# A change to a kernel

A Trainium2 kernel in raw Bass. Each change is traced through the code before it is run; then its result is given, and at the end why.

## The inputs

From the reference program:

~~~python
D_MODEL = 1024
BATCH = 1
SEQ = 256
DEPTH = 1
HEAD_DIM = 64
N_NSA_HEADS = 8
N_NSA_KV = 2
NSA_REP = N_NSA_HEADS // N_NSA_KV
N_FOX_HEADS = 4
N_SB_HEADS = 4
D_NSA = N_NSA_HEADS * HEAD_DIM
D_FOX = N_FOX_HEADS * HEAD_DIM
D_SB = N_SB_HEADS * HEAD_DIM
D_MIX = D_NSA + D_FOX + D_SB
N_NSA_BRANCH = 3
CMP_LEN = 32
CMP_STRIDE = 16
CMP_HIDDEN = 128
SEL_LEN = 64
SEL_TOPK = 16
WINDOW = 512
Q_BLOCK = 128
N_EXPERTS = 32
TOP_K = 4
D_EXPERT = D_MODEL
SWIGLU_LIMIT = 7.0
SWIGLU_ALPHA = 1.702
MOE_BLOCK = 256
DEEPNORM_ALPHA = (2 * DEPTH) ** 0.25
DEEPNORM_BETA = (8 * DEPTH) ** -0.25
LN_EPS = 1e-5
RMS_EPS = 1e-6
NEG_INF = -1e30
FORGET_BIAS_INIT = 3.0
COL_NSA_Q = D_NSA
COL_NSA_KV = N_NSA_BRANCH * 2 * N_NSA_KV * HEAD_DIM
COL_NSA_GATE = N_NSA_BRANCH * N_NSA_HEADS
COL_FOX_QKV = 3 * D_FOX
COL_FOX_F = N_FOX_HEADS
COL_SB_QKV = 3 * D_SB
OFF_NSA_KV = COL_NSA_Q
OFF_NSA_GATE = OFF_NSA_KV + COL_NSA_KV
OFF_FOX_QKV = OFF_NSA_GATE + COL_NSA_GATE
F32 = jnp.float32
~~~

The reference program's inputs, by name, type and shape:

~~~text
x: float32 [1, 256, 1024]
w_in: float32 [1, 1024, 2844]
b_in: float32 [1, 2844]
cmp_pos_k: float32 [1, 32, 64]
cmp_pos_v: float32 [1, 32, 64]
cmp_w1_k: float32 [1, 2048, 128]
cmp_w2_k: float32 [1, 128, 64]
cmp_w1_v: float32 [1, 2048, 128]
cmp_w2_v: float32 [1, 128, 64]
g_out: float32 [1, 1024]
w_out: float32 [1, 1024, 1024]
ln1_g: float32 [1, 1024]
ln1_b: float32 [1, 1024]
router_w: float32 [1, 1024, 32]
router_b: float32 [1, 32]
w_gate_up: float32 [1, 32, 1024, 2048]
b_gate_up: float32 [1, 32, 2048]
w_down: float32 [1, 32, 1024, 1024]
b_down: float32 [1, 32, 1024]
ln2_g: float32 [1, 1024]
ln2_b: float32 [1, 1024]
~~~

## The kernel

This version passes the check below. Parts that the changes do not touch are left out, as marked.

~~~python
from contextlib import ExitStack
import concourse.bass as bass
from concourse import mybir
ALU = mybir.AluOpType
ACT = mybir.ActivationFunctionType
AX = mybir.AxisListType
F32 = mybir.dt.float32
BF16 = mybir.dt.bfloat16
U32 = mybir.dt.uint32
I32 = mybir.dt.int32
P = 128
TOKENS = 256
TB = TOKENS // P
D = 1024
KT = D // P
DH = 64
CMP_LEN, CMP_STRIDE, CMP_BLOCKS = 32, 16, 16
N_EXPERTS = 32
# ... lines 19 to 23 left out
MAX_EXTRA = (TOKENS - SLOTS) // XSLOTS
# ... lines 25 to 42 left out
def hybrid_layer(nc, x, w_in, b_in, pos_k, pos_v, w1_k, w2_k, w1_v, w2_v, g_out, w_out, ln1_g, ln1_b,
                 router_w, router_b, w_gu, b_gu, w_dn, b_dn, ln2_g, ln2_b, out):
    with ExitStack() as ctx:
        def sb(name, cols, dt=F32):
            return ctx.enter_context(nc.sbuf_tensor(name, [P, cols], dt))
# ... lines 48 to 69 left out
            def take(cols, **shape):
                a = region[:, at[0]:at[0] + cols]
                at[0] += cols
                if shape:
                    names = " ".join(shape)
                    a = a.rearrange(f"p ({names}) -> p {names}", **shape)
                return a
            return take
        X = sb("X", TB * D)
        x_sb = X[:, :].rearrange("p (b d) -> p b d", b=TB)
        S1 = sb("S1", KT * TOKENS)
        oT = S1[:, :].rearrange("p (k t) -> p k t", k=KT)
        bgu = S1[:, :]
        S2 = sb("S2", 6656)
        take = carver(S2[:, :])
        x1T = take(KT * TOKENS, k=KT, t=TOKENS)
        xT = x1T
        y = take(TB * D, b=TB, d=D)
        lng = take(D)
        lnb = take(D)
        rw = take(KT * N_EXPERTS, k=KT, e=N_EXPERTS)
        take = carver(S2[:, KT * TOKENS:])
        alibi = take(8 * 384, h=8, k=384)
        causal = take(384)
        dist = take(384)
        take = carver(S2[:, :])
        xg = take(KT * 2 * SLOTS, k=KT, s=2 * SLOTS)
# ... lines 97 to 103 left out
        xgx = yx[:, 0:KT * XSLOTS].rearrange("p (j q s) -> p j q s", j=2, q=4)
        xrows = yx[:, KT * XSLOTS:2 * KT * XSLOTS]
# ... lines 106 to 112 left out
        yf = S2[:, 0:TB * D].rearrange("p (b d) -> p b d", b=TB)
        take = carver(reg_a)
        fg, fb = take(D), take(D)
        x_plain = take(TB * D, b=TB, d=D)
# ... lines 117 to 123 stand in the diff
        pidx = take(SLOTS)
        posm = take(EXPERTS_PADDED * TB, e=EXPERTS_PADDED, b=TB)
        wts = take(EXPERTS_PADDED * TB, e=EXPERTS_PADDED, b=TB)
        lg = take(TB * N_EXPERTS, b=TB, e=N_EXPERTS)
        msk = take(TB * N_EXPERTS, b=TB, e=N_EXPERTS)
        m8 = take(TB * 8, b=TB, e=8)
        oh4 = take(TB * 4 * N_EXPERTS, b=TB, e=N_EXPERTS, k=4)
        st = take(TB * 12 + 4 * TB)
        rb = take(N_EXPERTS)
# ... lines 133 to 136 left out
        curx = take(2)
        xw = take(2)
        ecnt = take(2)
# ... lines 140 to 145 stand in the diff
        take = carver(reg_b)
        QUARTER = GU // GU_CHUNKS
        qn = take(4 * TOKENS, r=4, t=TOKENS)
# ... lines 149 to 153 left out
        take = carver(reg_b[:, QUARTER:])
# ... lines 155 to 162 left out
        neg_ge = take(P)
        take_b = take
        take = carver(reg_b[:, QUARTER:QUARTER + 4096])
# ... lines 166 to 171 stand in the diff
        hidT = take(64)
        take = carver(reg_b[:, kv2_at:QUARTER])
        VCZ = take(512, h=8, d=DH)
# ... lines 175 to 177 left out
        take = carver(S2[:, 5888:])
# ... lines 179 to 185 left out
        take = carver(reg_a[:, 0:GU // 2])
# ... lines 187 to 190 left out
        sp = [take(768) for _ in range(2)]
        zm = [take(768) for _ in range(2)]
        lfb = WB[:, GU + lfb_at:GU + lfb_at + TB * 4 * P].rearrange("p (b h q) -> p b h q", b=TB, h=4)
        lgT = S2[:, 6400:6656].rearrange("p (b t) -> p b t", b=TB)
        take = take_b
# ... lines 196 to 210 left out
        ones1 = take(1)
        PB = [ctx.enter_context(nc.psum_tensor(f"PB{i}", [P, 512], F32)) for i in range(8)]
        names = """x_in smalls rows_ld rows_ps bv_ld w1ld wo_ld wo2_ld ln_ld ln2_ld bdn_ld bgu_ld cst zer xt_ps xt_sb proj
# ... lines 214 to 220 stand in the diff
        s_win = [sem(f"s_win{i}") for i in range(len(W_IN_GROUPS))]
        s_gul = [[sem(f"s_gul{e}{c}") for c in range(GU_CHUNKS)] for e in range(2)]
# ... lines 223 to 249 left out
        NSA = 8
        op_order = [(0, b, h) for b in range(TB) for h in range(2)] + \
# ... lines 252 to 257 stand in the diff
        def need(eng, what):
            n, v = ready[what]
# ... lines 260 to 262 left out
            def link(ins):
                n[0] += 1
                ins.then_inc(s[name], 1)
                eng.wait_ge(s[name], n[0])
            return link
        @block.sync
        def _(sp_):
            sp = sp_
            sp.dma_start(x_sb, x[0].rearrange("(b p) d -> p b d", p=P)).then_inc(s["x_in"], 16)
            w_v = w_in[0].rearrange("(k p) n -> p k n", p=P)
            for dst, src in ((rows[0:16, :], pos_k[0].rearrange("(j a) d -> j (a d)", a=2)),
# ... lines 274 to 282 left out
                sp.dma_start(dst, src).then_inc(s["rows_ld"], 16)
            for i, (a, b) in enumerate(W_IN_GROUPS):
                sp.dma_start(w_in_g[i], w_v[:, :, a:b]).then_inc(s_win[i], 16)
                if i == 2:
                    for kv, w in enumerate((w1_k, w1_v)):
                        sp.dma_start(w1[kv], w[0].rearrange("(j p) n -> p j n", p=P)).then_inc(s["w1ld"], 16)
                if i == 0:
                    for c, n, at, _ in toks.values():
                        sp.dma_start(bV[:, at:at + n], b_in[0:1, c:c + n].broadcast_to([P, n])).then_inc(s["bv_ld"], 16)
            gu_v = w_gu[0].rearrange("e (h p m) n -> e p h m n", p=P, h=2)
            dn_v = w_dn[0].rearrange("e (h p m) n -> e p h m n", p=P, h=2)
            def load_gu(i, par, c):
                kk = KT // GU_CHUNKS
                src = gu_v[2 * i + par] if isinstance(i, int) else gu_v[bass.ds(2 * i + par, 1)].rearrange("e p h m n -> (e p) h m n")
                sp.dma_start(gu_slot[par][:, kk * c:kk * c + kk, :], src[:, c // 2, 2 * (c % 2):2 * (c % 2) + 2, :]).then_inc(s_gul[par][c], 16)
            def load_dn(i, par, c):
                kk = KT // DN_CHUNKS
                src = dn_v[2 * i + par] if isinstance(i, int) else dn_v[bass.ds(2 * i + par, 1)].rearrange("e p h m n -> (e p) h m n")
                sp.dma_start(dn_slot[:, kk * c:kk * c + kk, :], src[:, c // 2, 2 * (c % 2):2 * (c % 2) + 2, :]).then_inc(s_dnl[par][c], 16)
            def count_extra_blocks(e):
                n = sp.value_load(nx[0:1, e:e + 1] if isinstance(e, int) else nx[0:1, bass.ds(e, 1)], min_val=0, max_val=MAX_EXTRA)
# ... lines 304 to 309 stand in the diff
            sp.wait_ge(s["proj"], outputs.index("vf.1") + 1)
            for g in range(2):
                sp.dma_start(wo_sb[64 * g:64 * g + 64, 0:4, :],
                             w_out[0, 256 * g:256 * g + 256, :].rearrange("(r p) n -> p r n", p=DH)).then_inc(s["wo_ld"], 16)
            sp.wait_ge(s["proj"], len(outputs))
            sp.wait_ge(s["fb_ps"], 1)
# ... lines 316 to 325 stand in the diff
            sp.wait_ge(s["pv"], NU + 2)
            sp.wait_ge(s["oscaled"], 8)
# ... lines 328 to 338 left out
            def next_gu(i, par):
                for c in range(GU_CHUNKS):
                    xc = use_by_extra_blocks(c)
                    sp.wait_ge(s["guc"], i * (2 * GU_CHUNKS) + (par * GU_CHUNKS + c + 1))
                    sp.wait_ge(s["xguc"], xc)
                    load_gu(i + 1, par, c)
            def next_dn(i, par):
                for c in range(DN_CHUNKS):
                    xc = use_by_extra_blocks(c)
                    sp.wait_ge(s["dn_used"], i * (2 * DN_CHUNKS) + (par * DN_CHUNKS + c + 1))
                    sp.wait_ge(s["xdnc"], xc)
# ... lines 350 to 363 left out
            sp.wait_ge(s["xguc"], use_by_extra_blocks(GU_CHUNKS - 1))
            for t, src in ((fg, ln2_g), (fb, ln2_b)):
                sp.dma_start(t, src[0:1, :].broadcast_to([P, D])).then_inc(s["ln2_ld"], 16)
# ... lines 367 to 373 left out
        def _(pool):
# ... lines 375 to 427 left out
            for j in range(2):
                pool.wait_ge(s["zcp"], j + 1)
# ... lines 430 to 435 stand in the diff
                    .then_inc(s["rms_p"], 1)
            def reciprocal_deviation(n):
                pool.wait_ge(s["lnstat"], n + 1)
                o = 24 + 4 * (n % 2)
# ... lines 440 to 445 stand in the diff
        def _(act):
            link = chain(act, "a_self")
            for dst, src in ((w2sb[:, 0:DH], w2_k[0]), (w2sb[:, DH:2 * DH], w2_v[0]),
                             (rb, router_b[0:1, :].broadcast_to([P, N_EXPERTS]))):
                act.dma_start(dst, src).then_inc(s["smalls"], 16)
            for b in (1, 3):
                act.wait_ge(s["xt_ps"], b + 1)
                act.activation(xT[:, 2 * b:2 * b + 2, :].rearrange("p k t -> p (k t)"), PB[b][:, :], ACT.Copy)\
# ... lines 454 to 456 left out
            def bias_copy(dst, src, name, p0, p1):
                return act.activation(dst, src, ACT.Identity, bias=cols[p0:p1, bcol[name]:bcol[name] + 1])
# ... lines 459 to 478 left out
            act.activation(gs, gs, ACT.Exp, scale=-1.0).then_inc(s["g_exp"], 1)
# ... lines 480 to 488 left out
            def pta(u):
# ... lines 490 to 492 left out
                act.activation(PT[u % 2][:, 0:384], PB[4][:, 0:384], ACT.Copy).then_inc(s["pta"], 1)
            def squares(i):
# ... lines 495 to 503 left out
                act.activation(oT[:, i, :], ps, ACT.Copy, scale=cols[:, G_OUT_COL + i:G_OUT_COL + i + 1]).then_inc(s["oscaled"], 1)
            for t in range(NSA + 3):
                if t < NSA:
                    exps(t)
                if t == 1:
                    act.wait_ge(s["pct"], 1)
                    act.activation(PcT, PB[5][:, 0:256], ACT.Copy).then_inc(s["pct_sb"], 1)
# ... lines 511 to 521 left out
            act.wait_ge(s["ttr"], NSA)
            act.activation(y[:, 0, :], x_sb[:, 0, :], ACT.Copy, scale=ALPHA)
            act.activation(y[:, 1, :], x_sb[:, 1, :], ACT.Copy, scale=ALPHA).then_inc(s["xa"], 1)
            for j in range(2):
                act.wait_ge(s["zcp"], j + 1)
                link(act.activation(sp[j], zc[j], ACT.Abs))
                link(act.activation(sp[j], sp[j], ACT.Exp, scale=-1.0))
                if j == 0:
                    exps(NSA)
            for j in range(2):
                act.activation(sp[j], sp[j], ACT.Ln, bias=1.0).then_inc(s["sps"], 1)
            exps(NSA + 1)
            pta(NSA)
            for j in range(2):
                act.wait_ge(s["arg"], j + 1)
                act.activation(zm[j], zm[j], ACT.Exp).then_inc(s["aexp"], 1)
                if j == 0:
                    squares(4)
                    pta(NSA + 1)
            for i in (5, 6, 7):
                squares(i)
# ... lines 543 to 557 stand in the diff
            for b in range(TB):
                act.wait_ge(s["ract"], b + 1)
                act.activation(lg[:, b, :], lg[:, b, :], ACT.Exp).then_inc(s["rsum"], 1)
            def slots_to_sbuf(h, bank, n):
                act.wait_ge(s["ga"], n)
                act.activation(xg[:, 4 * h:4 * h + 4, :].rearrange("p k s -> p (k s)"), PB[bank][:, :], ACT.Copy)\
# ... lines 564 to 568 left out
            def extra_slots():
# ... lines 570 to 572 left out
                act.activation(xrows, PB[4][:, 0:256], ACT.Copy).then_inc(s["xgs"], 1)
                act.wait_ge(s["xgt"], xc)
                act.activation(yx[:, 0:KT * XSLOTS], PB[4][:, 256:512], ACT.Copy).then_inc(s["xxg"], 1)
# ... lines 576 to 586 left out
            def extra_outputs():
                act.wait_ge(s["xdnc"], act.snap(act.snap(xcount, min_val=0, max_val=96) * 4 + DN_CHUNKS, min_val=1, max_val=4 * 97))
                act.activation(yx, PB[6][:, :], ACT.Copy).then_inc(s["xyd"], 1)
# ... lines 590 to 601 left out
            def expert_output(e, n):
                act.wait_ge(s["dn_used"], n * DN_CHUNKS)
                act.activation(ysb[64 * e:64 * e + 64, 1, :], PB[7][64:128, :], ACT.Copy).then_inc(s["ysb_ok"], 1)
# ... lines 605 to 614 left out
            act.wait_ge(s["wt_ps"], 1)
            act.activation(CT[:, 0, :], PB[1][:, 0:P], ACT.Copy).then_inc(s["ysb_ok"], 1)
# ... lines 617 to 634 left out
            for b in range(TB):
                for h in range(2):
                    c = slice(512 * h, 512 * h + 512)
                    act.activation(x_plain[:, b, c].rearrange("p (q m) -> p q m", q=P),
                                   x_sb[:, b, c].rearrange("p (m q) -> p q m", q=P), ACT.Copy, scale=ALPHA)\
                       .then_inc(s["xa"], 1)
            act.wait_ge(s["ct"], PAIRS + 1)
            act.activation(CT_last[:, :, :].rearrange("p b t -> p (b t)"), PB[6][:, 0:256], ACT.Copy).then_inc(s["ct_sb"], 1)
# ... lines 643 to 646 left out
            act.activation(y_last[64:128, :], PB[7][64:128, :], ACT.Copy).then_inc(s["ysb_ok"], 1)
        @block.tensor
        def _(pe):
            mm_, tr = pe.matmul, pe.transpose
            def every_fourth(a, m):
                return a.rearrange("p (q m) -> p m q", m=4)[:, m, :]
            def mm(o, l, r, start, stop):
                return mm_(o, l, r, start=start, stop=stop, skip_group_check=True)
# ... lines 655 to 663 left out
            tr(PB[7][:, 0:N_ROWS], rows[0:N_ROWS, :], ident[0:N_ROWS, 0:N_ROWS]).then_inc(s["rows_ps"], 1)
            pe.wait_ge(s["xt_sb"], 4)
            def stay_busy(bank, n):
                for _ in range(n):
                    mm(bank[:, 0:2 * P], ident, before, True, True)
            def project(n):
# ... lines 670 to 673 left out
                if n >= NL:
                    pe.wait_ge(s[("pta", "ptb")[n - NL]], NSA)
# ... lines 676 to 706 left out
            tr(PB[5][:, 0:64], hx[0:64, :], ident[0:64, 0:64]).then_inc(s["hidt"], 1)
            project(9)
            pe.wait_ge(s["hidt_sb"], 1)
            pe.wait_ge(s["smalls"], 48)
# ... lines 711 to 735 left out
            def transposes(u):
                pe.wait_ge(s["scaled"], u + 1)
                l = L[u % 3]
                for h in range(2):
                    if u >= 1:
                        pe.wait_ge(s["pta" if h == 0 else "ptb"], u)
# ... lines 742 to 747 left out
                    tr(PB[4 + h][:, 256:384], l[:, 384 + 256 * h:512 + 256 * h], ident).then_inc(s["pts"], 1)
            def values(u):
# ... lines 750 to 754 left out
                pe.wait_ge(s["pta"], u + 1)
                pe.wait_ge(s["ptb"], u + 1)
# ... lines 757 to 765 left out
            def gate_sums():
                pe.wait_ge(s["logf"], 1)
                pe.wait_ge(s["tables"], 11)
                pe.wait_ge(s["ttr"], NSA)
# ... lines 770 to 815 left out
                    ins = mm(o[:, P:256], V[:, 1, c:c + DH], zm[j][:, 512 + P * h:512 + P * h + P], False, True)
                ins.then_inc(s["pv"], 1)
            def group_squares(g):
                pe.wait_ge(s["ssq_acc"], (3, 4, 5)[g])
                if g > 0:
                    pe.wait_ge(s["rms_in"], g)
                for b in range(TB):
                    mm(PB[0][:, 2 * g + b:2 * g + b + 1], ssq[:, g, P * b:P * b + P], ones1, g == 0 and b == 0,
                       True).then_inc(s["ssqm"], 1)
            def out_project(n):
                g, b, h = op_order[n]
                bank = PB[op_bank[n]]
                pe.wait_ge(s["oscaled"], (4, 6, 8)[g])
                if n >= 6:
                    pe.wait_ge(s["ymix"], n - 4)
                if n == 4:
                    pe.wait_ge(s["pta"], NU)
                if n == 5:
                    pe.wait_ge(s["ptb"], NU)
# ... lines 835 to 843 left out
            scores(NSA)
# ... lines 845 to 847 left out
            scores(NSA + 1)
            transposes(NSA)
# ... lines 850 to 855 left out
            values(NSA)
            transposes(NSA + 1)
# ... lines 858 to 863 stand in the diff
            sb_values(0)
            out_project(2)
# ... lines 866 to 869 left out
            out_project(4)
            out_project(5)
# ... lines 872 to 909 stand in the diff
            acc = lambda b, h: PB[2 * b + h]
            def gather(h, bank, parts=range(4)):
                for k in parts:
                    for b in range(TB):
                        ins = mm(PB[bank][:, P * k:P * k + P], x_sb[:, b, P * (4 * h + k):P * (4 * h + k) + P],
                                 oh[:, b, :], k == 0 and b == 0, b == TB - 1)
                if k == 3:
                    ins.then_inc(s["ga"], 1)
# ... lines 918 to 946 left out
            def gate_up(e, loaded, n):
                for c in range(GU_CHUNKS):
                    pe.wait_ge(s_gul[e][c], 16 * loaded)
                    gate_up_chunk(c, e).then_inc(s["guc"], 1)
                pe.wait_ge(s["oht"], n)
# ... lines 952 to 958 left out
            def extra_down_chunk(c):
                for k in range(2 * c, 2 * c + 2):
                    for h in range(2):
                        r = 64 * h + 32 * (k % 2)
                        ins = mm(PB[6][r:r + 32, :], actTx[:, k % 4, 32 * (k // 4):32 * (k // 4) + 32],
                                 dn_slot[:, k, 512 * h:512 * h + 512], k < 2, k >= KT - 2)
                return ins
            def down(e, loaded, n, first=False):
                pe.wait_ge(s["actT"], n)
                if not first:
                    pe.wait_ge(s["ysb_ok"], n)
                    pe.wait_ge(s["ysb_dv"], n - 1)
                for c in range(DN_CHUNKS):
                    pe.wait_ge(s_dnl[e][c], 16 * loaded)
                    down_chunk(c).then_inc(s["dn_used"], 1)
            def act_transposes(n):
                pe.wait_ge(s["act"], n)
                for c in range(4):
                    ins = tr(PB[5][:, P * c:P * c + P], every_fourth(act_sb, c), ident)
                ins.then_inc(s["at"], 1)
            def weight_transposes():
                for b in range(TB):
# ... lines 981 to 987 stand in the diff
                for r in range(4):
                    ins = mm(PB[1][32 * r:32 * r + 32, 0:P], lg[:, r // 2, :], ident, True, True)
                ins.then_inc(s["wt_ps"], 1)
# ... lines 991 to 998 left out
            def extra_gather():
# ... lines 1000 to 1002 left out
                for b in range(TB):
                    for q in range(4):
                        ins = mm(PB[4][32 * q:32 * q + 32, 0:256], ohx[:, b, :], x_sb[:, b, 256 * q:256 * q + 256],
# ... lines 1006 to 1027 left out
            def extra_blocks(e, loaded, t, pb4_pb6_copied, copies, outputs_copied):
                count = pe.value_load(nx[0:1, t:t + 1] if isinstance(t, int) else nx[0:1, bass.ds(t, 1)], min_val=0,
                                      max_val=MAX_EXTRA)
                with pe.If(count > 0):
                    with pe.Fori(0, count):
                        pe.wait_ge(s[pb4_pb6_copied], copies)
                        extra_gather()
                        for c in range(GU_CHUNKS):
                            extra_gate_up_chunk(c, e).then_inc(s["xguc"], 1)
                        extra_gate_up_bias(e).then_inc(s["xgu"], 1)
                        pe.wait_ge(s["ysb_ok"], outputs_copied + 1)
                        if not (isinstance(outputs_copied, int) and outputs_copied == 0):
                            pe.wait_ge(s["ysb_dv"], outputs_copied)
# ... lines 1041 to 1044 left out
                        for c in range(DN_CHUNKS):
                            pe.wait_ge(s_dnl[e][c], 16 * loaded)
                            extra_down_chunk(c).then_inc(s["xdnc"], 1)
# ... lines 1048 to 1053 left out
            pe.wait_ge(s["ysb_ok"], 1)
# ... lines 1055 to 1060 left out
            with pe.Fori(0, PAIRS - 1) as i:
                gate_up(1, i + 1, 2 * i + 2)
                pe.wait_ge(s["ohs"], i + 2)
# ... lines 1064 to 1073 left out
                pe.wait_ge(s["ysb_ok"], 2 * i + 3)
                pe.wait_ge(s["ysb_dv"], 2 * i + 2)
# ... lines 1076 to 1084 left out
            def last_weight_transposes():
                pe.wait_ge(s["ohs"], PAIRS + 2)
# ... lines 1087 to 1090 left out
            for c in range(GU_CHUNKS):
                pe.wait_ge(s_gul[1][c], 16 * PAIRS)
                gate_up_chunk(c, 1).then_inc(s["guc"], 1)
                if c == 0:
                    pe.wait_ge(s["ysb_ok"], N_EXPERTS)
                    pe.wait_ge(s["ysb_dv"], N_EXPERTS - 1)
# ... lines 1097 to 1100 left out
            pe.wait_ge(s["oht"], N_EXPERTS)
            gate_up_bias(1).then_inc(s["gu"], 1)
            pe.wait_ge(s["xa"], 1 + 2 * TB)
# ... lines 1104 to 1110 left out
            pe.wait_ge(s["ysb_ok"], N_EXPERTS + 1)
            pe.wait_ge(s["ysb_dv"], N_EXPERTS)
# ... lines 1113 to 1117 left out
        def _(dve):
            link = chain(dve, "v_self")
            ts, tt, stt, cp = dve.tensor_scalar, dve.tensor_tensor, dve.scalar_tensor_tensor, dve.tensor_copy
# ... lines 1121 to 1124 left out
            tt(fold, fold, ident[:, 96:128], ALU.add).then_inc(s["foldok"], 1)
# ... lines 1126 to 1196 left out
            tt(VCZ, PB[7][:, 0:DH].unsqueeze(1).broadcast_to([P, 8, DH]),
               vmask.unsqueeze(2).broadcast_to([P, 8, DH]), ALU.mult).then_inc(s["kcv_sb"], 1)
# ... lines 1199 to 1203 left out
            tt(Lc3, Lc3, cmx.unsqueeze(2).broadcast_to([P, 16, 16]), ALU.subtract).then_inc(s["cexp_in"], 1)
            evict(11)
            def compressed_probabilities():
# ... lines 1207 to 1214 left out
                tt(Lc3, Lc3, csm.unsqueeze(2).broadcast_to([P, 16, 16]), ALU.mult).then_inc(s["pc"], 1)
            def ttr(u):
# ... lines 1217 to 1221 left out
                for c in range(4):
                    qb, h = c // 2, c % 2
                    w = (P, 256)[qb]
                    src = PB[2 + h][:, P * qb:P * qb + w]
                    tab = (fbias if kind == "fox" else alibi)[:, 2 * r + h, (0, P)[qb]:(P, 384)[qb]]
                    dst = l[:, 256 * qb + w * h:256 * qb + w * h + w]
                    ins = dve.tensor_tensor_reduce(dst, src, tab, 1.0, -3.0e38, ALU.add, ALU.max, m[:, c:c + 1])
                link(ins)
                ts(nmx[u % 3], m, -1.0, None, ALU.mult).then_inc(s["ttr"], 1)
            def scale(u):
# ... lines 1232 to 1243 left out
            def ptb(u):
# ... lines 1245 to 1247 left out
                cp(PT[u % 2][:, 384:768], PB[5][:, 0:384]).then_inc(s["ptb"], 1)
            def add_square(i):
                kind, r = o_order[i]
                if r > 0:
                    dve.wait_ge(s["oscaled"], i + 1)
                    a = ssq[:, {"nsa": 0, "fox": 1, "sb": 2}[kind], :]
                    tt(a, a, sq, ALU.add).then_inc(s["ssq_acc"], 1)
                    dve.wait_ge(s["ssq_acc"], sum(1 for _, q in o_order[:i + 1] if q > 0))
            for t in range(NSA + 3):
# ... lines 1257 to 1268 left out
                if t == 7:
                    dve.wait_ge(s["lf_act"], 1)
                    stt(lf, V[:, :, V_F:V_F + 4], 0.0, lt, ALU.min, ALU.subtract).then_inc(s["logf"], 1)
                    dve.wait_ge(s["logf"], 1)
                    for b in range(TB):
                        cp(lfb[:, b, :, :], lf[:, b, :].unsqueeze(2).broadcast_to([P, 4, P])).then_inc(s["logf"], 1)
                if t == NSA + 1:
                    dve.wait_ge(s["clq"], 1)
                    cp(ncq.rearrange("p b h -> p (b h)"), PB[3][:, 0:8]).then_inc(s["clq_sb"], 1)
# ... lines 1278 to 1286 left out
            def copy_sb_scores(j):
                dve.wait_ge(s["zs"], j + 1)
                cp(zc[j][:, 512:768], PB[0][:, 0:256])
                cp(zc[j][:, 0:512], PB[1][:, :]).then_inc(s["zcp"], 1)
            def softplus(j):
# ... lines 1292 to 1294 left out
                tt(sp[j], sp[j], strict_01, ALU.mult).then_inc(s["spm"], 1)
            def sb_exponent(j):
                dve.wait_ge(s["incl"], j + 1)
                tt(zm[j][:, 512:768], zm[j][:, 512:768], PB[2 * j][:, 0:256], ALU.add)
                tt(zm[j][:, 0:512], zm[j][:, 0:512], PB[2 * j + 1][:, :], ALU.add).then_inc(s["arg"], 1)
# ... lines 1300 to 1312 left out
            ptb(NSA + 1)
            def mean_square(g):
                dve.wait_ge(s["ssqm"], 2 * g + 2)
                ts(rms[:, 2 * g:2 * g + 2], PB[0][:, 2 * g:2 * g + 2], 1.0 / (512, 256, 256)[g], RMS_EPS, ALU.mult,
                   ALU.add).then_inc(s["rms_in"], 1)
            def add_mixed(n):
                g, b, h = op_order[n]
                dve.wait_ge(s["op"], n + 1)
                dve.wait_ge(s["rms_p"], g + 1)
                if n > 0:
                    dve.wait_ge(s["ymix"], n)
                yh = y[:, b, 512 * h:512 * h + 512]
                stt(yh, PB[op_bank[n]][:, :], rms[:, 2 * g + b:2 * g + b + 1], yh, ALU.mult, ALU.add)\
                    .then_inc(s["ymix"], 1)
            mean_square(0)
            dve.wait_ge(s["xa"], 1)
            add_mixed(0)
            add_square(5)
            add_mixed(1)
            add_mixed(2)
            add_square(7)
            add_mixed(3)
            mean_square(1)
            add_mixed(4)
            add_mixed(5)
            mean_square(2)
            def half_stats(v, b, h):
                return dve.bn_stats(st[:, 12 * b + 6 * h:12 * b + 6 * h + 6], v[:, b, 512 * h:512 * h + 512])
            def by_rows(a):
# ... lines 1342 to 1389 stand in the diff
            dve.wait_ge(s["routed"], 1)
            tt(oh.rearrange("p b (e s) -> p b e s", e=2), iota_s.unsqueeze(1).unsqueeze(1).broadcast_to([P, TB, 2, SLOTS]),
               posm[:, 0:2, :].rearrange("p e b -> p b e").unsqueeze(3).broadcast_to([P, TB, 2, SLOTS]), ALU.is_equal)\
                .then_inc(s["ohs"], 1)
            count = PB[2][:, 64:96]
            n_sum = [oh4[:, 0, 8 * j:8 * j + 8, :].rearrange("p e k -> p (e k)") for j in range(2)]
            link(ts(n_sum[0], count, float(SLOTS), None, ALU.is_gt))
            for j in range(1, MAX_EXTRA):
                dst = nx[:, 0:N_EXPERTS] if j == MAX_EXTRA - 1 else n_sum[j % 2]
                ins = stt(dst, count, float(SLOTS + XSLOTS * j), n_sum[(j - 1) % 2], ALU.is_gt, ALU.add)
# ... lines 1400 to 1402 left out
            for b in range(TB):
                dve.wait_ge(s["rsum"], b + 1)
                link(dve.tensor_tensor_reduce(lg[:, b, :], lg[:, b, :], msk[:, b, :], 1.0, 0.0, ALU.mult, ALU.add,
# ... lines 1406 to 1413 left out
            def one_hots(step):
# ... lines 1415 to 1420 left out
                ins.then_inc(s["ohs"], 1)
            def expert_rows(e):
                ts(sel[:, e, :], pidx, ecnt[:, e:e + 1], None, ALU.is_equal).then_inc(s["oht"], 1)
            def next_expert_rows(e, n):
                ts(ecnt[:, e:e + 1], ecnt[:, e:e + 1], 2.0, None, ALU.add).then_inc(s["cse"], 1)
                dve.wait_ge(s["cse"], n)
# ... lines 1427 to 1434 left out
            def activations(gate, up, rows, a, g_ok, clip, sig, done, count):
                g, u, a = gt[0:rows, :], ut[0:rows, :], a[0:rows, :]
                ts(g, gate, LIMIT, None, ALU.min).then_inc(s[g_ok], 1)
                ts(u, up, LIMIT, -LIMIT, ALU.min, ALU.max).then_inc(s[clip], 1)
                dve.wait_ge(s[clip], count)
                dve.wait_ge(s[sig], count)
                stt(a, u, 1.0, a, ALU.add, ALU.mult).then_inc(s[done], 1)
# ... lines 1442 to 1445 left out
            def extra_one_hots():
# ... lines 1447 to 1449 left out
                dve.wait_ge(s["xin"], dve.snap(xexperts, min_val=1, max_val=N_EXPERTS))
                dve.wait_ge(s["xdnc"], earlier)
                ts(curx, curx, -float(XSLOTS), None, ALU.add).then_inc(s["xcur"], 1)
                dve.wait_ge(s["xcur"], xc)
# ... lines 1454 to 1468 left out
            def expert_output(e, n):
                dve.wait_ge(s["dn_used"], n * DN_CHUNKS)
                cp(ysb[64 * e:64 * e + 64, 0, :], PB[7][0:64, :]).then_inc(s["ysb_dv"], 1)
# ... lines 1472 to 1474 left out
            def first_extra_slots(t):
                at = (lambda a: a[:, t:t + 1, :]) if isinstance(t, int) else (lambda a: a[:, bass.ds(t, 1), :])
                n = extra_count(t)
                with dve.If(n > 0):
                    ts(curx, at(posm).rearrange("p e b -> p (e b)"), -float(SLOTS - XSLOTS), None, ALU.add)
                    cp(xw, at(wts).rearrange("p e b -> p (e b)")).then_inc(s["xin"], 1)
# ... lines 1481 to 1493 left out
            def next_one_hots(i):
                cp(curp, posm[:, 2:4, :].rearrange("p e b -> p (e b)") if isinstance(i, int) else
                   posm[:, bass.ds(2 * i + 2, 2), :].rearrange("p e b -> p (e b)"))
                cp(curw, wts[:, 2:4, :].rearrange("p e b -> p (e b)") if isinstance(i, int) else
                   wts[:, bass.ds(2 * i + 2, 2), :].rearrange("p e b -> p (e b)")).then_inc(s["cur"], 1)
                dve.wait_ge(s["cur"], i + 1)
                dve.wait_ge(s["ct"], i + 1)
                dve.wait_ge(s["ga"], 2 * i + 2)
# ... lines 1502 to 1524 left out
            ins.then_inc(s["ohs"], 1)
# ... lines 1526 to 1570 left out
~~~

## The check

Each version is built for the chip and then run in the instruction-level simulator with its race detector on. The run must end, and the outputs must be finite and agree with the reference within bounds. A version can fail by a data race, a semaphore race, a deadlock, NaN or inf, wrong values, a read of memory that it has not written, or a refusal by the build. The simulator fills memory that was never written with NaN and refuses most reads of bytes that still belong to an earlier tile.

## Change 1, to the kernel above

~~~diff
--- before.py
+++ after.py
@@ -117,7 +117,7 @@
         y_last = take(512)
         CT_last = take(TB * P, b=TB, t=P)
         ohw_last = take(TB * P, b=TB, s=P)
-        K = sb("K", 1202)
+        K = sb("K", 1346)
         take = carver(K[:, :])
         ident = take(P)
         iota_s = take(SLOTS)
@@ -140,6 +140,12 @@
         row1 = take(16)
         before = take(2 * P)
         fold = take(N_EXPERTS)
+        gcol = take(KT)
+        bcol8 = take(KT)
+        gsum = take(N_EXPERTS)
+        bsum = take(N_EXPERTS)
+        rest = take(TB * N_EXPERTS, b=TB, e=N_EXPERTS)
+        rwg = oh4.rearrange("p b e k -> p (b e k)").rearrange("p (k e) -> p k e", k=KT)
         idx8 = sb("idx8", TB * 8, U32)
         nx = sb("nx", EXPERTS_PADDED, I32)
         idx4f = sb("idx4f", TB * 4)
@@ -166,6 +172,9 @@
         L = [take(768) for _ in range(3)]
         PT = [take(768) for _ in range(2)]
         Lc = take(256)
+        rwb = L[1][:, 0:KT * N_EXPERTS].rearrange("p (k e) -> p k e", k=KT)
+        half_sums = L[1][:, 256:512].rearrange("p (v k e) -> p v k e", v=2, k=4)
+        feature_sums = L[1][:, 512:512 + 2 * N_EXPERTS].rearrange("p (v e) -> p v e", v=2)
         take = carver(reg_b[:, QUARTER + 4096:QUARTER + 4096 + 4 * 288])
         sq = take(256)
         ssq = take(3 * 256, g=3, t=TOKENS)
@@ -214,7 +223,7 @@
         ev_dve ev_act kvp_ok g_in g_exp hid hid_dve hid_act hidt hidt_sb kcv kcv_sb csc cexp_in cexp pc pct
         pct_sb logf lf_act clq clq_sb fb_ps fb_ok tables masks sc ttr exp scaled pts pta ptb pv oscaled
         ssq_acc zs zcp sps zmk spm incl arg aexp ssqm rms_in rms_p op ymix lnstat lnp x1ok x1t x1tsb lgt
-        route ract rsum cntp routed xin ysb_ok ysb_dv clip cur cse xclip xcur wt_ps xa ohs oht ga
+        rw_ld rwg_ok sums x1n x1s route ract rsum cntp routed xin ysb_ok ysb_dv clip cur cse xclip xcur wt_ps xa ohs oht ga
         xg_ok guc g_ok sig act at actT dn_used ct ct_sb comb xoh xga xxg xct xctd xgu gu xguc xdnc xgok xsig
         xact xat xactT xyd fout outd v_self a_self p_self lgp lgc foldok nx_ok wts_ok xgs xgt""".split()
         s = {n: sem("s_" + n) for n in names}
@@ -252,6 +261,7 @@
                    [(g, b, h) for b in range(TB) for g in (1, 2) for h in range(2)]
         op_bank = [7] + [1 + n % 5 for n in range(len(op_order) - 1)]
         x1t_bank = lambda b, h: (6, 4)[b] + h
+        x1t_order = [(1, 0), (0, 0), (0, 1), (1, 1)]
         op_k = ((0, 1, 2, 3), (4, 5), (6, 7))
         o_order = [("nsa", r) for r in range(4)] + [("fox", 0), ("fox", 1), ("sb", 0), ("sb", 1)]
         o_index = {k: i for i, k in enumerate(o_order)}
@@ -304,6 +314,9 @@
                 sp.reg_add(xcount, xcount, n)
             def use_by_extra_blocks(c):
                 return sp.snap(sp.snap(xcount, min_val=0, max_val=96) * 4 + (c + 1), min_val=1, max_val=4 * 97)
+            for t, src in ((gcol, ln1_g), (bcol8, ln1_b)):
+                sp.dma_start(t.rearrange("p (h m) -> p h m", h=2),
+                             src[0].rearrange("(h p m) -> p h m", p=P, h=2)).then_inc(s["rw_ld"], 16)
             sp.wait_ge(s["proj"], len(early))
             for c in (2, 3):
                 load_gu(0, 0, c)
@@ -316,10 +329,10 @@
             sp.dma_start(wo_sb[:, 4:8, :], w_out[0, 512:1024, :].rearrange("(r p) n -> p r n", p=P)).then_inc(s["wo2_ld"], 16)
             sp.wait_ge(s["fb_ok"], 1)
             sp.wait_ge(s["ttr"], NSA)
+            sp.dma_start(rw.rearrange("p (h m) e -> p h m e", h=2),
+                         router_w[0].rearrange("(h p m) e -> p h m e", p=P, h=2)).then_inc(s["rw_ld"], 16)
             for t, src in ((lng, ln1_g), (lnb, ln1_b)):
                 sp.dma_start(t, src[0:1, :].broadcast_to([P, D])).then_inc(s["ln_ld"], 16)
-            sp.dma_start(rw.rearrange("p (h m) e -> p h m e", h=2),
-                         router_w[0].rearrange("(h p m) e -> p h m e", p=P, h=2)).then_inc(s["ln_ld"], 16)
             sp.wait_ge(s["pv"], NSA)
             need(sp, outputs[-1])
             load_gu(0, 1, 0)
@@ -430,6 +443,16 @@
                 if j == 0:
                     pool.wait_ge(s["masks"], 6)
                 pool.tensor_tensor(zm[j], zc[j], strict_add, ALU.add).then_inc(s["zmk"], 1)
+            pool.wait_ge(s["rw_ld"], 48)
+            pool.wait_ge(s["pta"], NSA)
+            pool.wait_ge(s["ptb"], NSA)
+            pool.tensor_tensor(rwg, rw, gcol.unsqueeze(2).broadcast_to([P, KT, N_EXPERTS]), ALU.mult).then_inc(s["rwg_ok"], 1)
+            pool.tensor_tensor(rwb, rw, bcol8.unsqueeze(2).broadcast_to([P, KT, N_EXPERTS]), ALU.mult).then_inc(s["rwg_ok"], 1)
+            pool.wait_ge(s["rwg_ok"], 2)
+            pool.tensor_tensor(half_sums[:, 0], rwg[:, 0:4, :], rwg[:, 4:8, :], ALU.add)
+            link(pool.tensor_tensor(half_sums[:, 1], rwb[:, 0:4, :], rwb[:, 4:8, :], ALU.add))
+            link(pool.tensor_tensor(half_sums[:, :, 0:2, :], half_sums[:, :, 0:2, :], half_sums[:, :, 2:4, :], ALU.add))
+            pool.tensor_tensor(feature_sums, half_sums[:, :, 0, :], half_sums[:, :, 1, :], ALU.add).then_inc(s["rwg_ok"], 1)
             for g in range(3):
                 pool.wait_ge(s["rms_in"], g + 1)
                 pool.tensor_tensor(rms[:, 2 * g:2 * g + 2], rms[:, 2 * g:2 * g + 2], half[:, 0:2], ALU.pow)\
@@ -440,6 +463,11 @@
                 pool.tensor_tensor(st[:, o + 2:o + 3], st[:, o + 1:o + 2], half[:, 0:1], ALU.pow).then_inc(s["lnp"], 1)
             for b in range(TB):
                 reciprocal_deviation(b)
+                for h in range(2):
+                    pool.wait_ge(s["x1s"], 2 * b + h + 1)
+                    xh = x_sb[:, b, 512 * h:512 * h + 512].rearrange("p (m q) -> p m q", q=P)
+                    pool.tensor_tensor(xh, xh, lnb[:, 512 * h:512 * h + 512].rearrange("p (q m) -> p m q", q=P), ALU.add)\
+                        .then_inc(s["x1ok"], 1)
             for b in range(TB):
                 reciprocal_deviation(TB + b)
         @block.scalar
@@ -543,15 +571,22 @@
             act.wait_ge(s["op"], 12)
             act.dma_start(bgu[0:N_EXPERTS, :], b_gu[0]).then_inc(s["bgu_ld"], 16)
             act.dma_start(bgu[32:32 + N_EXPERTS, 0:D], b_gu[0][:, D:2 * D]).then_inc(s["bgu_ld"], 16)
-            for b in range(TB):
+            def scale_rows(b):
+                act.wait_ge(s["lnp"], b + 1)
                 for h in range(2):
-                    act.wait_ge(s["x1t"], 2 * b + h + 1)
-                    act.activation(x1T[:, 4 * h:4 * h + 4, P * b:P * b + P],
-                                   PB[x1t_bank(b, h)][:, :].rearrange("p (k t) -> p k t", k=4), ACT.Copy)\
-                       .then_inc(s["x1tsb"], 1)
-                act.wait_ge(s["lgp"], b + 1)
-                act.activation(lgT[:, b, :], PB[b][:, 0:P], ACT.Copy).then_inc(s["lgc"], 1)
-            act.wait_ge(s["x1ok"], 2 * TB)
+                    act.wait_ge(s["x1n"], 2 * b + h + 1)
+                    xh = x_sb[:, b, 512 * h:512 * h + 512]
+                    act.activation(xh, xh, ACT.Copy, scale=st[:, 24 + 4 * b + 2:24 + 4 * b + 3]).then_inc(s["x1s"], 1)
+            scale_rows(0)
+            for n, (b, h) in enumerate(x1t_order):
+                act.wait_ge(s["x1t"], n + 1)
+                act.activation(x1T[:, 4 * h:4 * h + 4, P * b:P * b + P],
+                               PB[x1t_bank(b, h)][:, :].rearrange("p (k t) -> p k t", k=4), ACT.Copy)\
+                   .then_inc(s["x1tsb"], 1)
+            act.wait_ge(s["lgp"], 1)
+            act.activation(lgT[:, :, :].rearrange("p b t -> p (b t)"), PB[0][:, 0:256], ACT.Copy).then_inc(s["lgc"], 1)
+            scale_rows(1)
+            act.wait_ge(s["route"], 1)
             for r in range(4):
                 h = r % 2
                 act.dma_start(ysb[32 * r:32 * r + 32, h, :], b_dn[0][:, 512 * h:512 * h + 512]).then_inc(s["bdn_ld"], 16)
@@ -858,6 +893,8 @@
             pe.wait_ge(s["arg"], 1)
             group_squares(0)
             out_project(1)
+            pe.wait_ge(s["rwg_ok"], 3)
+            mm(PB[0][:, 64:128], before[:, P:256], feature_sums, False, True).then_inc(s["sums"], 1)
             pe.wait_ge(s["ymix"], 1)
             values(NSA + 1)
             pe.wait_ge(s["arg"], 2)
@@ -872,38 +909,31 @@
             group_squares(2)
             for n in range(6, 12):
                 out_project(n)
-            pe.wait_ge(s["ln_ld"], 48)
             pe.wait_ge(s["foldok"], 1)
+            for b, h in x1t_order:
+                pe.wait_ge(s["ymix"], 12 if (b, h) == (1, 1) else 11)
+                for k in range(4):
+                    ins = tr(PB[x1t_bank(b, h)][:, P * k:P * k + P], every_fourth(y[:, b, 512 * h:512 * h + 512], k), ident)
+                    if k < 2:
+                        ins.then_inc(s[("xguc", "xdnc")[k]], 1)
+                ins.then_inc(s["x1t"], 1)
+            pe.wait_ge(s["sums"], 2)
+            for k in range(KT):
+                if k % 4 == 0:
+                    pe.wait_ge(s["x1tsb"], (2, 4)[k // 4] + (k == 0))
+                q = 32 * (k % 4)
+                ins = mm(PB[0][q:q + 32, 0:256], rwg[:, k, :], x1T[:, k, :], k < 4, k >= 4)
+            ins.then_inc(s["lgp"], 1)
+            stay_busy(PB[3], 1)
+            pe.wait_ge(s["lgc"], 1)
             for b in range(TB):
-                if b == 1:
-                    stay_busy(PB[3], 5)
-                for h in range(2):
-                    pe.wait_ge(s["x1ok"], 2 * b + h + 1)
-                    if b == 1 and h == 0:
-                        pe.wait_ge(s["ymix"], 12)
-                    for k in range(4):
-                        ins = tr(PB[x1t_bank(b, h)][:, P * k:P * k + P],
-                                 x_sb[:, b, P * (4 * h + k):P * (4 * h + k) + P], ident)
-                        if k < 2:
-                            ins.then_inc(s[("xguc", "xdnc")[k]], 1)
-                    ins.then_inc(s["x1t"], 1)
-                if b == 0:
-                    pe.wait_ge(s["ymix"], 11)
-                stay_busy(PB[3], 1)
-                for k in range(KT):
-                    if k % 4 == 0:
-                        pe.wait_ge(s["x1tsb"], 2 * b + k // 4 + 1)
-                    q = 32 * (k % 4)
-                    ins = mm(PB[b][q:q + 32, 0:P], rw[:, k, :], x1T[:, k, P * b:P * b + P], k < 4, k >= 4)
-                ins.then_inc(s["lgp"], 1)
-                pe.wait_ge(s["lgc"], b + 1)
-                mm(PB[b][:, 256:256 + N_EXPERTS], lgT[:, b, :], fold, True, True).then_inc(s["lgt"], 1)
+                ins = mm(PB[1][:, N_EXPERTS * b:N_EXPERTS * b + N_EXPERTS], lgT[:, b, :], fold, b == 0, True)
+            ins.then_inc(s["lgt"], 1)
+            stay_busy(PB[3], 5)
             pe.wait_ge(s["route"], 1)
             mm(PB[2][:, 0:32], before[:, 0:P], msk[:, 0, :], True, False)
             mm(PB[2][:, 32:64], before[:, P:256], msk[:, 0, :], False, False)
             mm(PB[2][:, 64:96], before[:, P:256], msk[:, 0, :], False, False)
-            stay_busy(PB[3], 2)
-            pe.wait_ge(s["route"], 2)
             mm(PB[2][:, 32:64], before[:, 0:P], msk[:, 1, :], False, False)
             mm(PB[2][:, 64:96], before[:, P:256], msk[:, 1, :], False, True).then_inc(s["cntp"], 1)
             stay_busy(PB[3], 2)
@@ -981,7 +1011,9 @@
                     ins = tr(PB[6][:, P * b:P * b + P], ohw[:, b, :], ident)
                 ins.then_inc(s["ct"], 1)
             pe.wait_ge(s["ohs"], 1)
+            pe.wait_ge(s["x1ok"], 3)
             gather(0, 6)
+            pe.wait_ge(s["x1ok"], 4)
             gather(1, 7)
             def expert_weight_transposes():
                 pe.wait_ge(s["wts_ok"], 1)
@@ -1342,48 +1374,67 @@
                 return a.rearrange("p (m q) -> p q m", q=P)
             def in_order(a):
                 return a.rearrange("p (q m) -> p q m", q=P)
-            def norm(v, b, n, g, bt, dst, loaded, place=lambda a: a, view=lambda a: a):
+            def spread(b, half_first):
                 o = 24 + 4 * b
+                link(half_first)
                 link(dve.bn_aggr(st[:, o:o + 2], st[:, 12 * b:12 * b + 12]))
                 ts(st[:, o + 1:o + 2], st[:, o + 1:o + 2], LN_EPS, None, ALU.add).then_inc(s["lnstat"], 1)
-                dve.wait_ge(s[loaded], 48 if loaded == "ln_ld" else 32)
-                for h in range(2):
-                    c = slice(512 * h, 512 * h + 512)
-                    ins = stt(v[:, b, c], v[:, b, c], st[:, o:o + 1], g[:, c], ALU.subtract, ALU.mult)
-                link(ins)
-                dve.wait_ge(s["lnp"], n)
-                for h in range(2):
-                    c = slice(512 * h, 512 * h + 512)
-                    yield stt(place(dst[:, b, c]), view(v[:, b, c]), st[:, o + 2:o + 3], view(bt[:, c]), ALU.mult, ALU.add)
+            def centred(b, h):
+                c = slice(512 * h, 512 * h + 512)
+                stt(by_rows(x_sb[:, b, c]), in_order(y[:, b, c]), st[:, 24 + 4 * b:24 + 4 * b + 1], in_order(lng[:, c]),
+                    ALU.subtract, ALU.mult).then_inc(s["x1n"], 1)
+            def logit_rest(b):
+                o = 24 + 4 * b
+                dve.wait_ge(s["lnp"], b + 1)
+                link(ts(rest[:, b, :], gsum, st[:, o:o + 1], st[:, o + 2:o + 3], ALU.mult, ALU.mult))
+                link(tt(rest[:, b, :], bsum, rest[:, b, :], ALU.subtract))
+            dve.wait_ge(s["sums"], 1)
+            dve.wait_ge(s["smalls"], 48)
+            cp(gsum, PB[0][:, 64:96])
+            tt(bsum, PB[0][:, 96:128], rb, ALU.add).then_inc(s["sums"], 1)
+            dve.wait_ge(s["sums"], 2)
+            add_mixed(6)
+            dve.wait_ge(s["ymix"], 7)
+            link(half_stats(y, 0, 0))
+            add_mixed(7)
+            dve.wait_ge(s["ymix"], 8)
+            spread(0, half_stats(y, 0, 1))
+            dve.wait_ge(s["ln_ld"], 32)
+            centred(0, 0)
+            add_mixed(8)
+            centred(0, 1)
+            add_mixed(9)
+            logit_rest(0)
+            add_mixed(10)
+            dve.wait_ge(s["ymix"], 11)
+            link(half_stats(y, 1, 0))
+            add_mixed(11)
+            dve.wait_ge(s["ymix"], 12)
+            spread(1, half_stats(y, 1, 1))
+            centred(1, 0)
+            logit_rest(1)
+            centred(1, 1)
+            dve.wait_ge(s["lgt"], 1)
             for b in range(TB):
-                for n in ((6,), (8, 9, 10))[b]:
-                    add_mixed(n)
-                dve.wait_ge(s["ymix"], (7, 11)[b])
-                link(half_stats(y, b, 0))
-                add_mixed((7, 11)[b])
-                dve.wait_ge(s["ymix"], (8, 12)[b])
-                link(half_stats(y, b, 1))
-                for ins in norm(y, b, b + 1, lng, lnb, x_sb, "ln_ld", by_rows, in_order):
-                    ins.then_inc(s["x1ok"], 1)
-            def route(b):
-                dve.wait_ge(s["lgt"], b + 1)
-                link(tt(lg[:, b, :], PB[b][:, 256:256 + N_EXPERTS], rb, ALU.add))
-                link(dve.max(m8[:, b, :], lg[:, b, :]))
-                link(dve.max_index(idx8[:, 8 * b:8 * b + 8], m8[:, b, :], lg[:, b, :]))
-                link(cp(idx4f[:, 4 * b:4 * b + 4], idx8[:, 8 * b:8 * b + 4]))
-                link(tt(oh4[:, b, :, :], iota_s[:, 0:N_EXPERTS].unsqueeze(2).broadcast_to([P, N_EXPERTS, 4]),
-                        idx4f[:, 4 * b:4 * b + 4].unsqueeze(1).broadcast_to([P, N_EXPERTS, 4]), ALU.is_equal))
-                dve.tensor_reduce(msk[:, b, :], oh4[:, b, :, :], AX.X, ALU.add).then_inc(s["route"], 1)
+                link(stt(lg[:, b, :], PB[1][:, N_EXPERTS * b:N_EXPERTS * b + N_EXPERTS], st[:, 24 + 4 * b + 2:24 + 4 * b + 3],
+                         rest[:, b, :], ALU.mult, ALU.add))
+                ins = dve.max(m8[:, b, :], lg[:, b, :])
+            link(ins)
+            for b in range(TB):
+                ins = dve.max_index(idx8[:, 8 * b:8 * b + 8], m8[:, b, :], lg[:, b, :])
+            link(ins)
+            link(cp(idx4f.rearrange("p (b k) -> p b k", b=TB), idx8.rearrange("p (b j) -> p b j", b=TB)[:, :, 0:4]))
+            link(tt(oh4, iota_s[:, 0:N_EXPERTS].unsqueeze(1).unsqueeze(3).broadcast_to([P, TB, N_EXPERTS, 4]),
+                    idx4f.rearrange("p (b k) -> p b k", b=TB).unsqueeze(2).broadcast_to([P, TB, N_EXPERTS, 4]), ALU.is_equal))
+            dve.tensor_reduce(msk, oh4, AX.X, ALU.add).then_inc(s["route"], 1)
+            for b in range(TB):
                 ts(lg[:, b, :], lg[:, b, :], m8[:, b, 0:1], None, ALU.subtract).then_inc(s["ract"], 1)
-            dve.wait_ge(s["x1ok"], 2 * TB)
-            route(0)
             dve.memset(posm[:, N_EXPERTS:, :], NOT_ROUTED)
             dve.memset(wts[:, N_EXPERTS:, :], 0.0)
             dve.memset(ecnt[:, 0:1], 0.0)
             link(dve.memset(ecnt[:, 1:2], 1.0))
-            route(1)
             dve.wait_ge(s["cntp"], 1)
-            dve.wait_ge(s["route"], 2)
+            dve.wait_ge(s["route"], 1)
             pm = posm[:, 0:N_EXPERTS, :].rearrange("p e b -> p b e")
             link(stt(pm, PB[2][:, 0:2 * N_EXPERTS].rearrange("p (b e) -> p b e", b=TB), -NOT_ROUTED, msk, ALU.add, ALU.mult))
             ts(pm, pm, NOT_ROUTED, None, ALU.add).then_inc(s["routed"], 1)
~~~

### Trace

1. The diff, in order.
   - K grows from 1202 to 1346, with gcol, bcol8, gsum, bsum and rest new, and rwg a view of oh4.
   - rwb, half_sums and feature_sums are views of L[1].
   - Semaphores rw_ld, rwg_ok, sums, x1n and x1s are new, as is x1t_order.
   - SP loads gcol and bcol8, and moves the rw load from ln_ld to rw_ld.
   - Pool scales rw by gamma and beta, sums it over features, and later adds lnb into x_sb.
   - ACT scales x_sb rows, copies four transposes in the new order, copies PB[0] to lgT, and waits on route before the b_dn loads.
   - PE adds a "sums" matmul into PB[0][:, 64:128], transposes y instead of x_sb, and puts logits in PB[0] and folded logits in PB[1].
   - PE's gathers wait on x1ok. DVE gets new statistics, centring and batched routing.

2. Space in K. The additions are 8 + 8 + 32 + 32 + 64 = 144 columns, and 1202 + 144 = 1346. rwg takes 8*32 = 256 columns, which is 2*4*32, the size of oh4. rwb fills L[1][0:256], half_sums 256:512 and feature_sums 512:576, all inside 768. These sizes agree.

3. Do the rw_ld counts hold? gcol and bcol8 give 32 and rw gives 16, so `pool.wait_ge(s["rw_ld"], 48)` is the full total. ln_ld now totals 32, and DVE waits for 32. The rw load keeps its earlier waits on fb_ok and ttr. Closed by the totals.

4. Is L[1] free when Pool writes it? Units with u % 3 == 1 are 1, 4 and 7; units 8 and 9 use L[2] and L[0]. Pool waits for pta and ptb at 8, so ACT and DVE have copied out unit 7's transposes and PE has finished reading L[1]. For the weight chunk that later lands there, SP waits `s["pv"], NU + 2`. PE's sb_values calls come after the sums matmul, and the TensorE page has matmuls finishing in program order. L[1] is safe on both sides.

5. Pool's own chain. rwg and rwb raise rwg_ok to 1 and 2, then Pool waits for 2. The second half_sums add and the in-place add are linked, and the last add makes 3. All operands are SBUF, so Pool may touch them, and each core reads its own partitions. PE's wait for 3 is met by Pool alone.

6. Do the feature indices match? Row k = 4h + m of rw holds feature 512h + 4p + m. `every_fourth(y[...], k)` puts column 4q + k of half h on partition q. gcol uses the same split. The logit is rstd*(y·gw) + bsum - mean*rstd*gsum, which matches logit_rest followed by the last stt.

7. The new matmul is `mm(PB[0][:, 64:128], before[:, P:256], feature_sums, False, True)`. What are its bits? group_squares(0) issues start True at g = 0, b = 0 and clears bank 0's bits. out_project(1) writes op_bank[1] = 1 + 0 % 5 = 1. Columns 64:128 are therefore clear and are overwritten. The values are right if nothing else disturbs the bank.

8. Who else touches bank 0 at that time? group_squares(0) raises ssqm to 2. DVE's mean_square(0) waits `s["ssqm"], 2 * g + 2` = 2, then reads `PB[0][:, 2 * g:2 * g + 2]` and raises rms_in to 1. PE continues with out_project(1), waits `s["rwg_ok"], 3`, and writes columns 64:128 of bank 0 on all four quadrants. Is that write ordered after DVE's read?

9. Test each wait. The rwg_ok increments are in Pool's block before its `for g in range(3): pool.wait_ge(s["rms_in"], g + 1)`, so 3 does not imply rms_in 1. What feeds Pool there (rw_ld, pta, ptb at 8) lies earlier than mean_square(0). The printed wait of out_project(1) is oscaled 4, with no n >= 6 branch; its lines 835 to 843 are left out. `pe.wait_ge(s["ymix"], 1)`, which would order it through rms_p 1 and rms_in 1, comes after the new matmul. The write is also not before the read: DVE needs only ssqm 2, which fires before it. Nothing printed orders the two accesses.

10. Do disjoint columns rescue it? The Trainium skill's PSUM page says a TensorE write and a VectorE read on one bank and quadrant collide even at disjoint columns, and asks for guarding by bank × quadrant. group_squares itself follows this: for g > 0 it waits `s["rms_in"], g` although its columns 2g + b are disjoint too. The new matmul has no such wait. This is a bank conflict.

11. Later uses of bank 0. DVE reads the sums after mean_square(2), when all squares are done, and raises sums to 2. PE waits for 2 before the logits. op banks for n = 6..11 are 1,2,3,4,5,1, never 0. ACT copies PB[0] after lgp, and PE waits for lgc. This stretch closes.

12. Transposes. Order (1,0), (0,0), (0,1), (1,1) uses banks 4, 6, 7, 5. Banks 4 and 5 were last read by add_mixed(9) and add_mixed(10), and ymix 11 covers both. y(1,1) is final at ymix 12, which its branch waits for. Logit waits are x1tsb 3 at k = 0 and 4 at k = 4, covering both blocks of each half. xguc and xdnc still gain 4 each.

13. Folded logits. PB[1] was last read by add_mixed(11), covered by ymix 12. Block 0 starts with True and block 1 with False into cleared columns 32:64. DVE waits lgt 1.

14. Deadlock in normalisation? DVE logit_rest(1) needs lnp 2; Pool needs lnstat 2 and x1s 2; ACT's scale_rows(0) needs lnp 1 and x1n 2, issued before. The op 12 wait of ACT needs ymix up to 7, already reached. No cycle. x_sb passes DVE, ACT, Pool through x1n, x1s, x1ok, and gathers wait 3 and 4. Whether ysb overlays lnb, which Pool may still read at route 1, is in left-out lines and is not judged.

15. Weighing. Arithmetic, counts and slots hold. The one fault found is the sums matmul in bank 0 against mean_square(0), unordered on printed lines. The forecast is that the race detector reports it; the remaining doubt is the hidden lines of out_project and how the check treats disjoint columns.

Verdict before the run: it fails with a data race (chance of passing: 21 in 100).

### Result

The version failed with a data race.

~~~text
PsumBankConflict: PSUM bank conflict (core 0): PE WRITE(PB0) and the earlier DVE READ(PB0) both use PSUM bank 0, partitions 0-31, and nothing orders them: the earlier instruction is DVE instruction #256 and engine PE is only synchronized with DVE instructions through #252.
Prior Instruction I-3248 : DVE TensorScalarPtr wait:S[s_ssqm]>=2 out=[dt.float32@K_set+856:[[1346, 128], [1, 2]]] in=[dt.float32@PB0_set:[[512, 128], [1, 2]], 0.001953125, 0.000001] op0=AluOpType.mult reverse0=False op1=AluOpType.add reverse1=False apply_transpose=False is_tensor_scalar_addr=False is_scalar_tensor_tensor=False is_tensor_tensor_scan=False negate_second_output=False  update:S[s_rms_in]++1
Current Instruction I-1898 :  PE Matmult wait:S[s_rwg_ok]>=3 out=[dt.float32@PB0_set+64:[[512, 128], [1, 64]]] in=[dt.float32@WB_set+5376:[[40960, 128], [1, 64]], dt.float32@K_set+1030:[[1346, 128], [1, 128]]] start_tensor_calc=False stop_tensor_calc=True tile_size=(128, 128) tile_position=(0, 0)  update:S[s_sums]++1
~~~

## Trying a fix

Steps 8 to 10 found this fault. I-3248, waiting for s_ssqm 2, is mean_square(0)'s read of PB0; I-1898, waiting for s_rwg_ok 3, is the sums write at PB0+64. PE is synchronized only through DVE #252, not #256. PE needs rms_in 1 first.

~~~diff
--- before.py
+++ after.py
@@ -895,4 +895,5 @@
             out_project(1)
             pe.wait_ge(s["rwg_ok"], 3)
+            pe.wait_ge(s["rms_in"], 1)
             mm(PB[0][:, 64:128], before[:, P:256], feature_sums, False, True).then_inc(s["sums"], 1)
             pe.wait_ge(s["ymix"], 1)
~~~

The read itself raises rms_in to 1, so the wait orders the write after it. The next increment follows ssqm 4, which PE supplies later. No cycle arises: the ymix 1 wait right after the matmul already requires mean_square(0). No space or count changes. The remaining risk is a hidden second fault, such as ysb likely overlapping lnb when the b_dn loads start at route 1 without waiting for Pool. Chance of passing: 80 in 100.

The patched version failed with a data race.

~~~text
RaceCondition: Single-core race (core 0)
WRITE(S2) without proper synchronization with prior op READ(S2) which is Pool instruction #58, but this WRITE is only synchronized with Pool instructions through #56.
Prior Instruction I-816 :  PL TensorTensor wait:S[s_x1s]>=4 out=[dt.float32@X_set+1536:[[2048, 128], [1, 512]]] in=[dt.float32@X_set+1536:[[2048, 128], [1, 512]], dt.float32@S2_set+5632:[[6656, 128], [1, 4], [4, 128]]] op=AluOpType.add  update:S[s_x1ok]++1
Current Instruction I-3375 : DVE TensorTensor wait:S[s_routed]>=1 out=[dt.float32@S2_set+5952:[[6656, 128], [1, 256]]] in=[dt.float32@K_set+128:[[1346, 128], [0, 2], [0, 2], [1, 64]], dt.float32@K_set+256:[[1346, 128], [1, 2], [2, 2], [0, 64]]] op=AluOpType.is_equal  update:S[s_ohs]++1
~~~

### A second try, on top of the first

The first fault is gone and another that it hid shows. Pool #58, I-816, is the last lnb add: it waits for s_x1s 4, reads S2 from 5632, inside lnb at 5120:6144, and raises s_x1ok. I-3375 is DVE's is_equal write of oh, 256 columns from S2+5952; they overlap at 5952:6144. DVE has seen Pool only through #56. It waits for s_routed, which follows lgt, route and cntp; the logits use transposes of y, so nothing there waits for the add. The change moved that add to Pool and dropped DVE's wait for x1ok at 2 * TB. The oh write needs that wait back. The b_dn loads lost the same guard when route replaced x1ok on ACT; ysb likely shares that space, so they get it too.

~~~diff
--- before.py
+++ after.py
@@ -588,4 +588,5 @@
             scale_rows(1)
             act.wait_ge(s["route"], 1)
+            act.wait_ge(s["x1ok"], 2 * TB)
             for r in range(4):
                 h = r % 2
@@ -1441,4 +1442,5 @@
             ts(pm, pm, NOT_ROUTED, None, ALU.add).then_inc(s["routed"], 1)
             dve.wait_ge(s["routed"], 1)
+            dve.wait_ge(s["x1ok"], 2 * TB)
             tt(oh.rearrange("p b (e s) -> p b e s", e=2), iota_s.unsqueeze(1).unsqueeze(1).broadcast_to([P, TB, 2, SLOTS]),
                posm[:, 0:2, :].rearrange("p e b -> p b e").unsqueeze(3).broadcast_to([P, TB, 2, SLOTS]), ALU.is_equal)\
~~~

Pool raises x1ok once per half, so 4 is the full total and covers the last lnb read. Its inputs, lnp 2 and x1s 4, come from DVE and ACT lines issued before the new waits, so no cycle arises. The rest of DVE's one-hot work follows the oh write in its queue. The remaining risk is a left-out write over S2 or a later hidden race. Chance of passing: 82 in 100.

The patched version passed the check.

The run confirms that rms_in 1 and the restored x1ok waits together pass the check; the patched version was not run on a chip. DVE's wait cures the demonstrated race by real ordering. ACT's wait rests on a guess about ysb's place, was not tested alone and may be more order than needed: the b_dn loads no longer overlap Pool's last lnb adds. The second try said that lnp 2 comes from DVE or ACT lines; Pool raises it itself, after DVE's lnstat 2, which DVE raises before its new wait, so there is still no cycle. The change stays whole.

## Why change 1 failed

First rule: a TensorE write and a VectorE access in one PSUM bank and quadrant need an order even at disjoint columns. The message applies it, and the Trainium skill's PSUM page agrees. Before the change no matmul stood there, and later squares had `pe.wait_ge(s["rms_in"], g)`. A chip would be harmed if the two overlap in time, with PSUM_COLLISION and possibly wrong read data; not run.

Second rule: bytes may be written again only after their last reader has finished, on whichever engine it runs. Before the change `norm` read lnb on DVE, and DVE waited for all of x1ok before routing.

The trace in hindsight. The forecast was right. Steps 8 to 10 decided it, and the first message names exactly that pair. Step 9 leaned on unseen lines of `out_project`; the message settles that they gave no sufficient order, and step 15's doubt about disjoint columns is settled too.

The trace found one fault and there were two. Step 14 followed x_sb through x1ok but asked about Pool's late lnb reads only for ysb; the second run found the conflict with DVE's oh write, whose address is in left-out lines. The dropped x1ok wait was visible in the diff. Step 15's statement that the slots hold was therefore false: oh was written over lnb with no order after Pool's last read. Whether ysb overlays lnb stays open.

To carry over. When a matmul is inserted into a PSUM bank that another engine still reads, check that a chain of waits orders the write and the read wherever they share a quadrant, even if the columns are disjoint; a wait on the matmul's own operands does not order the bank unless it also implies that the read has finished. When a read moves to another engine, check that a wait, direct or through other engines, still orders its end before anything overwrites the bytes read.
